# A change to a kernel

A Trainium2 kernel in Tile. Each change is traced through the code before it is run; then its result is given, and at the end why.

## The inputs

From the reference program:

~~~python
D_MODEL = 1024
BATCH = 1
SEQ = 128
DEPTH = 1
DEC_BATCH = 1
DEC_SEQ = 1024
PAST_LEN = 128
GRID_W = 64
CHUNK = 128
D_G = 1024
G_HEADS = 8
G_DIM = D_G // G_HEADS
D_RNN = 1024
LRU_HEADS = 16
LRU_DIM = D_RNN // LRU_HEADS
CONV_W = 4
CONV_PAD_L = 2
LRU_C = 8.0
D_FF = 4 * D_MODEL
N_MOD = 6
EPS = 1e-6
SPLITS = [D_G, 2 * D_G, 2 * D_G + D_RNN, 2 * D_G + 2 * D_RNN, 2 * D_G + 2 * D_RNN + D_MODEL]
IN_COLS = 2 * D_G + 2 * D_RNN + 2 * D_MODEL
kernel_name = "hybrid_gmlp_rglru_diffusion_step"
_drawn_inputs = setup_inputs
def setup_inputs(seed: int = 0) -> dict:
    key = jax.random.key(seed)
    ks = jax.random.split(key, 32)
    nrm = lambda k, s, sc: jax.random.normal(k, s, jnp.float32) * sc
    p_lam = jax.random.uniform(ks[20], (DEPTH, 2, D_RNN), jnp.float32, 0.9, 0.999)
    return {
        'x_prompt': nrm(ks[0], (BATCH, SEQ, D_MODEL), 1.0),
        'x_sample': nrm(ks[1], (DEC_BATCH, DEC_SEQ, D_MODEL), 1.0),
        'state_lru': nrm(ks[2], (DEC_BATCH, DEPTH, 2, D_RNN), 0.5),
        'c': nrm(ks[3], (DEC_BATCH, D_MODEL), 1.0),
        'c_ctx': nrm(ks[4], (D_MODEL,), 1.0),
        'w_ada': nrm(ks[5], (DEPTH, D_MODEL, N_MOD * D_MODEL), 0.5 * D_MODEL ** -0.5),
        'b_ada': nrm(ks[6], (DEPTH, N_MOD * D_MODEL), 0.01),
        'g_pre_mix': 1.0 + nrm(ks[7], (DEPTH, D_MODEL), 0.05),
        'g_post_mix': 1.0 + nrm(ks[8], (DEPTH, D_MODEL), 0.05),
        'g_pre_mlp': 1.0 + nrm(ks[9], (DEPTH, D_MODEL), 0.05),
        'g_post_mlp': 1.0 + nrm(ks[10], (DEPTH, D_MODEL), 0.05),
        'w_in': nrm(ks[11], (DEPTH, D_MODEL, IN_COLS), D_MODEL ** -0.5),
        'g_sgu': 1.0 + nrm(ks[12], (DEPTH, D_G), 0.05),
        'w_sp': nrm(ks[13], (DEPTH, G_HEADS, CHUNK, CHUNK), CHUNK ** -0.5),
        'b_sp': 1.0 + nrm(ks[14], (DEPTH, G_HEADS, CHUNK), 0.05),
        'conv_w': nrm(ks[15], (DEPTH, CONV_W, D_RNN), CONV_W ** -0.5),
        'conv_b': nrm(ks[16], (DEPTH, D_RNN), 0.01),
        'w_ra': nrm(ks[17], (DEPTH, 2, LRU_HEADS, LRU_DIM, LRU_DIM), LRU_DIM ** -0.5),
        'b_ra': nrm(ks[18], (DEPTH, 2, D_RNN), 0.1),
        'w_ri': nrm(ks[19], (DEPTH, 2, LRU_HEADS, LRU_DIM, LRU_DIM), LRU_DIM ** -0.5),
        'b_ri': nrm(ks[21], (DEPTH, 2, D_RNN), 0.1),
        'lam': jnp.log(p_lam) - jnp.log1p(-p_lam),
        'w_br_g': nrm(ks[22], (DEPTH, D_G, D_MODEL), D_G ** -0.5),
        'w_br_r': nrm(ks[23], (DEPTH, D_RNN, D_MODEL), D_RNN ** -0.5),
        'w_out': nrm(ks[24], (DEPTH, D_MODEL, D_MODEL), D_MODEL ** -0.5),
        'w_ff1': nrm(ks[25], (DEPTH, D_MODEL, D_FF), D_MODEL ** -0.5),
        'w_ff2': nrm(ks[26], (DEPTH, D_FF, D_MODEL), D_FF ** -0.5),
    }
def setup_inputs(seed=0):
    import zlib
    import numpy as np
    out = dict(_drawn_inputs(seed))
    spreads = {}
    factors = {'state_lru': 7.429,
     'g_post_mix': 4.33,
     'g_pre_mlp': 3.628,
     'g_post_mlp': 4.108,
     'g_sgu': 7.947,
     'b_sp': 8.0,
     'b_ra': 2.868}
    for name, (base, spread) in spreads.items():
        noise = np.random.default_rng([zlib.crc32(name.encode()), seed]).standard_normal(out[name].shape)
        drawn = base * np.exp(spread * noise) if base else spread * noise
        out[name] = __import__('jax').numpy.asarray(drawn.astype(out[name].dtype))
    for name, factor in factors.items():
        out[name] = (out[name] * factor).astype(out[name].dtype)
    return out
~~~

## The kernel

This version passes the check below. Parts that the changes do not touch are left out, as marked.

~~~python
from contextlib import ExitStack
import concourse.bass as bass
import concourse.tile as tile
from concourse import mybir
from concourse._compat import with_exitstack
from concourse.bass_isa import ReduceOp
F32 = mybir.dt.float32
F32R = mybir.dt.float32r
AF = mybir.ActivationFunctionType
ALU = mybir.AluOpType
PSUM = bass.MemoryType.PSUM
P = 128
D = 1024
KT = D // P
NS = 1024
NP = 128
NT = NS + NP
NTT = NT // P
CW = 384
NC3 = NT // CW
SLOTS = 48
V_CW, V_CB, V_BG, V_LAM, V_H0 = 0, 32, 40, 72, 88
V_GPM, V_GSG, V_C, V_GPL, V_BADA = 104, 112, 120, 136, 144
NV = 192
@with_exitstack
def tile_layer(ctx: ExitStack, tc: tile.TileContext, x, vec, rows, bsp, w_spT, ident_in, w_ada1, w_ada, w_in, w_gate,
               w_br_g, w_br_r, w_out, w_ff1, w_ff2, y_p, y_s, st_out):
    nc = tc.nc
    pe, act, dve, pool, sp = nc.tensor, nc.scalar, nc.vector, nc.gpsimd, nc.sync
    ctx.enter_context(tc.manual_schedule())
    cp = ctx.enter_context(tc.tile_pool(name="cp", bufs=1))
    up = ctx.enter_context(tc.tile_pool(name="up", bufs=SLOTS))
    cnt = [0]
    def U(name, dt=F32, shape=(P, NT)):
        cnt[0] += 1
        return up.tile(list(shape), dt, tag="u", name=f"{name}_{cnt[0]}")
    def C(name, shape, dt=F32):
        return cp.tile(list(shape), dt, tag=name, name=name)
    def f32(t):
        return t.bitcast(F32)
    def split(src, name, shape=(P, NT), eng=None):
        hi, lo = U(name + "h", F32R, shape), U(name + "l", F32R, shape)
        act.activation(hi, src, AF.Copy)
        (eng or dve).tensor_tensor(lo, src, f32(hi), op=ALU.subtract)
        return hi, lo
    def chunks(ap):
        return ap.rearrange("p (c n) -> p c n", c=NC3)
    d_mr = [tc.dram_tile([P, NT], F32, name=f"d_mr{j}") for j in range(KT)]
    d_yr = [tc.dram_tile([P, NT], F32, name=f"d_yr{j}") for j in range(KT - 1)]
    d_ta = [tc.dram_tile([P, NT], F32, name=f"d_ta{j}") for j in range(KT)]
    d_tb = [tc.dram_tile([P, NT], F32, name=f"d_tb{j}") for j in range(KT)]
    d_x1 = [tc.dram_tile([P, D], F32, name=f"d_xa{t}") for t in range(NTT)]
    d_mod = [[tc.dram_tile([1, D], F32, name=f"d_mod{m}{v}") for v in range(2)] for m in range(4)]
    V = C("V", [P, NV])
    ident = C("ident", [P, P])
    sp.dma_start(V, vec)
    sp.dma_start(ident, ident_in)
    expo = C("expo", [P, 16])
    pool.memset(expo, -0.5)
    sil = C("sil", [P, KT, 2])
    tmp16 = C("tmp16", [P, KT, 2])
    cv = V[:, V_C:V_C + 16].rearrange("p (v k) -> p k v", v=2)
    act.activation(tmp16, cv, AF.Tanh, scale=0.5)
    dve.scalar_tensor_tensor(sil, tmp16, 1.0, cv, op0=ALU.add, op1=ALU.mult)
    dve.tensor_scalar(sil, sil, 0.5, None, op0=ALU.mult)
    def rsqrt_mean(dst, ss, eps):
        pool.tensor_scalar(ss, ss, 1.0 / D, eps, op0=ALU.mult, op1=ALU.add)
        pool.tensor_tensor(dst, ss, expo[:, :dst.shape[-1]], op=ALU.pow)
    w_in_cols = {"u": 0, "xr": 16, "gr": 24, "ga": 32, "gb": 40}
    stream = []
    for j in range(KT):
        stream += [("xr", j), ("gr", j)] + ([("gb", j - 1)] if j else [])
    stream += [("gb", KT - 1)] + [("ga", j) for j in range(4)]
    stream += [("br", j) for j in range(KT)]
    stream += [("ga", j) for j in range(4, KT)]
    stream += [("u", j) for j in range(KT)]
    stream += [("bg", j) for j in range(KT)]
    stream += [("f1", j) for j in range(32)]
    def wsrc(kind, j):
        if kind in w_in_cols:
            return w_in[w_in_cols[kind] + j]
        return {"br": w_br_r, "bg": w_br_g, "f1": w_ff1}[kind][j]
    wraw, wconv, wopen = {}, {}, {}
    wpos = [0]
    def w_load(i):
        if i < len(stream) and i not in wraw:
            t = U("wr", F32, (P, D))
            sp.dma_start(t, wsrc(*stream[i]))
            wraw[i] = t
    def w_hi(i, eng=None):
        if i < len(stream) and i not in wconv:
            w_load(i)
            raw = wraw.pop(i)
            wraw[i] = None
            hi, lo = U("wh", F32R, (P, D)), U("wl", F32R, (P, D))
            if eng is None:
                act.activation(hi, raw, AF.Copy)
            else:
                eng.tensor_copy(hi, raw)
            wconv[i] = (hi, lo)
            wopen[i] = raw
    def w_lo(i, eng=None):
        if i in wopen:
            hi, lo = wconv[i]
            (eng or dve).tensor_tensor(lo, wopen.pop(i), f32(hi), op=ALU.subtract)
    def w_convert(i):
        w_hi(i)
        w_lo(i)
    def w_next(kind, j, ahead=True, load=True):
        i = wpos[0]
        assert stream[i] == (kind, j), (stream[i], kind, j)
        w_convert(i)
        wpos[0] += 1
        if load:
            w_load(i + 1)
            w_load(i + 2)
        if ahead:
            w_convert(i + 1)
        return wconv.pop(i)
    def kmm(ps, W, X, k, passes, cs=range(NC3)):
        for p in passes:
            w, v = ((W[0], 0), (W[0], 1), (W[1], 0))[p]
            for c in cs:
                pe.matmul(ps(c), w[:, k * P:(k + 1) * P], X[k][v](c), start=k == 0 and p == 0, stop=k == KT - 1 and p == 2)
    def colmm(ps, W, X, cs=range(NC3), ks=range(KT), between=None, at=()):
        n = 0
        for k in ks:
            for p in range(3):
                kmm(ps, W, X, k, (p,), cs)
                n += NC3
                if between is not None and n in at:
                    next(between)
    def acc(t):
        return lambda c: t[:, c * CW:(c + 1) * CW]
# ... lines 135 to 141 left out
    sils = U("sils", F32R, (P, KT, P))
    act.activation(sils, silp, AF.Copy)
    dve.tensor_tensor(tmp16, sil, f32(sils[:, :, 0:2]), op=ALU.subtract)
    act.activation(sils[:, :, 2:4], tmp16, AF.Copy)
    xt, wa = [], {}
    for t in range(NTT):
        xt.append(U("x", F32, (P, D)))
        sp.dma_start(xt[t], x[t * P:(t + 1) * P, :])
    def ada1_load(g):
        for k in range(KT):
            wa[g, k] = U("wa", F32, (P, D))
            sp.dma_start(wa[g, k], w_ada1[g, k])
    ada1_load(0)
    def ada1_split(g, k, eng=None):
        return split(wa.pop((g, k)), "wa", (P, D), eng)
    def ada1_whole(k, pm):
        w = wa.pop((0, k))
        for q in range(2):
            pe.matmul(pm[q], silp[:, k, :], w[:, q * 512:(q + 1) * 512], start=k == 0, stop=False)
    def ada1(k, pm, w):
        for q in range(2):
            for i in range(2):
                pe.matmul(pm[q], sils[:, k, :], w[i][:, q * 512:(q + 1) * 512], start=k == 0 and i == 0,
                          stop=k == KT - 1 and i == 1)
    def ada1_rows(pm):
        mrow = U("mrow", F32, (4, 2, 512))
        dve.tensor_copy(mrow[:, 0, :], pm[0][:4, :])
        act.activation(mrow[:, 1, :], pm[1][:4, :], AF.Copy)
        return mrow
    def ada1_cols(g, mrow, pmt):
        for i in range(8):
            pe.transpose(pmt[:, i * 4:i * 4 + 4], mrow[:, i // 4, i % 4 * P:(i % 4 + 1) * P], ident[:4, :4])
        o = A1B1.rearrange("p (m g k) v -> p m g k v", m=2, g=2)[:, :, g]
        pt = pmt[:, :32].rearrange("p (m k w v) -> p m k w v", m=2, k=4, w=2)
        bias = V[:, V_BADA:V_BADA + 16].rearrange("p (m g k) -> p m g k", m=2, g=2)[:, :, g]
        dve.tensor_tensor(o, pt[:, :, :, 0], bias.unsqueeze(3).to_broadcast([P, 2, 4, 2]), op=ALU.add)
        dve.tensor_tensor(o, o, pt[:, :, :, 1], op=ALU.add)
        gain = V[:, V_GPM + g * 4:V_GPM + g * 4 + 4].unsqueeze(2).to_broadcast([P, 4, 2])
        dve.scalar_tensor_tensor(o[:, 1], o[:, 1], 1.0, gain, op0=ALU.add, op1=ALU.mult)
    spl, e1, s1, s2, q1, sp2, sp4n, states = (
        C(n, [P, 16]) for n in ("spl", "e1", "s1", "s2", "q1", "sp2", "sp4n", "states"))
    hbg = C("hbg", [P, 32])
    def small():
# ... lines 185 to 202 left out
    pq = pqs.enter_context(tc.tile_pool(name="pq", bufs=2, space=PSUM, reuse_waits="tile"))
    def P1(name):
        cnt[0] += 1
        return pq.tile([P, 512], F32, tag="p1", name=f"{name}_{cnt[0]}")
    pm1 = [P1("pm") for q in range(2)]
    def warm_up(n):
        for i in range(n):
            pe.matmul(pm1[0], sils[:, 0, :], sils[:, :4, :].rearrange("p k n -> p (k n)"), start=True, stop=True)
    with tc.tile_pool(name="p0", bufs=2, space=PSUM, reuse_waits="tile") as p0:
        w_load(0)
# ... lines 213 to 215 left out
        def x_norm(t):
            act.activation(junk[:, :D], xt[t], AF.Square, accum_out=ss0[:, t:t + 1])
            rsqrt_mean(r0[:, t:t + 1], ss0[:, t:t + 1], 1e-6)
        def x_scale(t):
            dve.tensor_scalar(xt[t], xt[t], r0[:, t:t + 1], None, op0=ALU.mult)
        pts = {}
        def x_transpose(c, ks):
            for k in ks:
                pts[c, k] = p0.tile([P, CW], F32, tag="pt", name=f"pt{c}_{k}", bufs=4)
                for t in range(3):
                    pe.transpose(pts[c, k][:, t * P:(t + 1) * P], xt[3 * c + t][:, k * P:(k + 1) * P], ident)
        def x_evict(c, ks):
            for k in ks:
                o, pt = xT[k][:, c * CW:(c + 1) * CW], pts.pop((c, k))
                if k % 3 == 1:
                    act.activation(o, pt, AF.Copy)
                else:
                    dve.tensor_copy(o, pt)
        pm = [p0.tile([P, 512], F32, tag="pm", name=f"pm{q}", bufs=2) for q in range(2)]
# ... lines 235 to 239 left out
        x_transpose(*parts[0])
        xs = 4
        for i, part in enumerate(parts):
            new = i % 4 < 3 and xs < NTT
            if new:
                x_norm(xs)
            if i in (7, 9):
                ada1_whole((i - 7) // 2, pm)
# ... lines 248 to 250 left out
            if new:
                x_scale(xs)
                xs += 1
            if i in (9, 10):
                was[i - 5] = ada1_split(0, i - 5)
        del xt, junk
        for k in range(2, 4):
            ada1_whole(k, pm)
        for k in range(4, KT):
            if k not in was:
                was[k] = ada1_split(0, k)
            ada1(k, pm, was.pop(k))
        w_hi(0)
        w_lo(0, pool)
        w_hi(1)
        w_lo(1, pool)
        mrow = ada1_rows(pm)
        warm_up(6)
        pmt = p0.tile([P, CW], F32, tag="pt", name="pmt", bufs=4)
        ada1_cols(0, mrow, pmt)
        warm_up(9)
    with tc.tile_pool(name="pa", bufs=2, space=PSUM, reuse_waits="tile") as pa:
        bank3 = [0]
        def P3(name):
            cnt[0] += 1
            bank3[0] ^= 1
            return pa.tile([P, NC3, 512], F32, tag=f"p3{bank3[0]}", name=f"{name}_{cnt[0]}", bufs=1)
        def pc(t):
            return lambda c: t[:, c, :CW]
        hT, X = [], []
        def modulate(k):
            h, hi, lo = xT[k], U("hh", F32R), U("hl", F32R)
            for v, s in ((0, slice(0, NS)), (1, slice(NS, NT))):
                A, B = A1[:, k, v:v + 1], B1[:, k, v:v + 1]
                for c in (slice(0, CW), slice(CW, NS)) if (k, v) == (0, 0) else (s,):
                    act.activation(hi[:, c], h[:, c], AF.Identity, scale=A, bias=B)
                dve.tensor_scalar(h[:, s], h[:, s], A, B, op0=ALU.mult, op1=ALU.add)
            dve.tensor_tensor(lo, h, f32(hi), op=ALU.subtract)
            xT[k] = None
            hT.append((hi, lo))
            X.append((acc(hi), acc(lo)))
        W0, W1 = w_next("xr", 0, ahead=False, load=False), w_next("gr", 0, ahead=False, load=False)
        px, pg = P3("xr"), P3("gr")
        def ada1_step(ks):
            for k in ks:
                ada1(k, pm1, ada1_split(1, k, pool if k % 2 else None))
        both = ((px, W0), (pg, W1))
        modulate(0)
        modulate(1)
        def k_both(k):
            for passes in ((0, 2), (1,)):
                for ps, W in both:
                    kmm(pc(ps), W, X, k, passes)
# ... lines 304 to 306 left out
        modulate(2)
        colmm(pc(px), W0, X, ks=(2,))
        ada1_step((4, 5))
        modulate(3)
        ada1_step((6, 7))
        mrow = ada1_rows(pm1)
        colmm(pc(pg), W1, X, ks=(2,))
        ada1_cols(1, mrow, P1("pmt"))
        w_load(2)
        w_load(3)
        modulate(4)
        colmm(pc(px), W0, X, ks=(3,))
        colmm(pc(pg), W1, X, ks=(3,))
        k_both(4)
        del mrow, silp, sils, pm
        for k in range(5, KT):
            modulate(k)
            colmm(pc(px), W0, X, ks=(k,))
            colmm(pc(pg), W1, X, ks=(k,))
        del W0, W1
        w_convert(2)
        def gate_hi(j):
            raw = U("gwr", F32, (P, 512))
            sp.dma_start(raw, w_gate[j])
            w = U("gw", F32R, (P, 1024))
            pool.tensor_copy(w[:, :512], raw)
            return raw, w
        def gate_lo(raw, w):
            dve.tensor_tensor(w[:, 512:], raw, f32(w[:, :512]), op=ALU.subtract)
            return w
        def col_matmul(kind, j, between=None, at=(), ahead=False):
            W = w_next(kind, j, ahead=ahead)
            ps = P3(kind)
            colmm(pc(ps), W, X, between=between, at=at)
            return ps
        def xr_evict(ps):
            xr = U("xr")
            act.activation(chunks(xr), ps[:, :, :CW], AF.Copy)
            return xr
        def conv(j, xr):
            xc = U("xc")
            w = lambda k: V[:, V_CW + k * 8 + j:V_CW + k * 8 + j + 1]
            dve.tensor_scalar(xc, xr, w(2), V[:, V_CB + j:V_CB + j + 1], op0=ALU.mult, op1=ALU.add)
            for s, e in ((0, NS), (NS, NT)):
                for k, d in ((0, -2), (1, -1), (3, 1)):
                    a, b = max(s, s - d), min(e, e - d)
                    dve.scalar_tensor_tensor(xc[:, a:b], xr[:, a + d:b + d], w(k), xc[:, a:b], op0=ALU.mult, op1=ALU.add)
            return xc
        def gates(j, gw, xs):
            th = []
            def steps():
                for d in range(2):
                    th.extend([U("th"), U("th")])
                    for h in range(2):
                        ps = P3("g")
                        bank3[0] ^= 1
                        i = d * 2 + h
                        for w in range(2):
                            for c in range(NC3):
                                pe.matmul(ps[:, c, :CW], gw[:, w * 512 + i * P:w * 512 + (i + 1) * P], acc(xs[h])(c),
                                          start=w == 0, stop=w == 1)
                        col = (d * KT + j) * 2 + h
                        o = slice(h * 64, h * 64 + 64)
                        for g in range(2):
                            q = slice(g * 64, g * 64 + 64)
                            act.activation(chunks(th[2 * d + (g ^ h)][o, :]), ps[q, :, :CW], AF.Tanh, scale=0.5,
                                           bias=hbg[q, col:col + 1])
                        yield
            return th, steps()
        def head_hi(xc, xs, h):
            o = slice(h * 64, h * 64 + 64)
            act.activation(xs[h][o, :], xc[o, :], AF.Copy)
        def head_lo(xc, xs):
            for h in range(2):
                o, r = slice(h * 64, h * 64 + 64), slice(64 - h * 64, 128 - h * 64)
                dve.tensor_tensor(xs[h][r, :], xc[o, :], f32(xs[h][o, :]), op=ALU.subtract)
        def decay_tanh(j, th, d):
            tp = U("tp")
            c = slice(d * 8 + j, d * 8 + j + 1)
            act.activation(tp, th[2 * d], AF.Tanh, scale=sp2[:, c], bias=sp2[:, c])
            return tp
        def decay_exp(j, th, d):
            c = slice(d * 8 + j, d * 8 + j + 1)
            act.activation(th[2 * d], th[2 * d], AF.Exp, scale=sp4n[:, c], bias=sp4n[:, c])
        def decay(th, tps):
            for d in range(2):
                a = th[2 * d]
                dve.scalar_tensor_tensor(a, a, 1.0, tps[d], op0=ALU.add, op1=ALU.mult)
                dve.tensor_scalar(a, a, -1.0, 1.0, op0=ALU.mult, op1=ALU.add)
        def norm_act(tps):
            ms = [U("m") for d in range(2)]
            for d in range(2):
                act.activation(ms[d], tps[d], AF.Sqrt, scale=0.25)
            return ms
        def scan(j, d, xc, th, m):
            a, thi = th[2 * d], th[2 * d + 1]
            dve.scalar_tensor_tensor(m, m, 2.5e-7, xc, op0=ALU.max, op1=ALU.mult)
            dve.scalar_tensor_tensor(m, thi, 1.0, m, op0=ALU.add, op1=ALU.mult)
            dve.scalar_tensor_tensor(m, a, 1.0, m, op0=ALU.add, op1=ALU.mult)
            for s, e in ((0, NS), (NS, NT)):
                init = V[:, V_H0 + d * 8 + j:V_H0 + d * 8 + j + 1] if s == 0 else 0.0
                o, aa, bb = thi[:, s:e], a[:, s:e], m[:, s:e]
                if d:
                    o, aa, bb = o[:, ::-1], aa[:, ::-1], bb[:, ::-1]
                dve.tensor_tensor_scan(o, aa, bb, init, op0=ALU.mult, op1=ALU.add)
            last = NS if d else NT - 1
            pool.tensor_copy(states[:, d * 8 + j:d * 8 + j + 1], thi[:, last:last + 1])
        def finish(j, th):
            h = th[1]
            dve.tensor_tensor(h, h, th[3], op=ALU.add)
            y = U("yr")
            dve.tensor_tensor(y, h, gg.pop(j), op=ALU.mult)
            if j + 1 < KT:
                sp.dma_start(d_yr[j], y)
            else:
                yr[j] = y
        def gelu(ps):
            gg = U("gg")
            act.activation(chunks(gg), ps[:, :, :CW], AF.Gelu_apprx_tanh)
            return gg
        def gate_tanh(ps, name):
            t = U(name)
            act.activation(chunks(t), ps[:, :, :CW], AF.Tanh, scale=0.5)
            return t
        def gb_tanh(j, ps):
            sp.dma_start(d_tb[j], gate_tanh(ps, "tb"))
        def ga_tanh(j, ps):
            sp.dma_start(d_ta[j], gate_tanh(ps, "ta"))
        yr, yrs = {}, []
        warm = C("warm", [P, 1])
        pool.memset(warm, 0.0)
        gg, xcs = {}, {}
        def yr_load(js):
            for j in js:
                yr[j] = U("yrl")
                sp.dma_start(yr[j], d_yr[j])
        def yr_split(js):
            for j in js:
                yrs.append(split(yr.pop(j), "yr"))
        raw, gw = gate_hi(0)
        w_hi(3)
        w_lo(3)
        small()
        gate_lo(raw, gw)
        xr = xr_evict(px)
        gg[0] = gelu(pg)
        del px, pg
        xc = conv(0, xr)
        xs = [U("xs", F32R), U("xs", F32R)]
        for h in range(2):
            head_hi(xc, xs, h)
        head_lo(xc, xs)
        pgr = prev = steps = late = None
        def inner(steps, j, th, tps, nxt):
            next(steps)
            if nxt:
                head_hi(*nxt, 0)
            yield
            next(steps)
            if nxt:
                head_hi(*nxt, 1)
            yield
            for s in steps:
                yield
        for j in range(KT + 1):
            more = j + 1 < KT
            kx, kg = (("xr", j + 1), ("gr", j + 1)) if more else (("gb", j), ("ga", 0)) if j < KT else (("ga", 1), ("ga", 2))
            px = col_matmul(*kx, between=steps, at=(12, 30))
            if prev:
                xcp, thp, tps = prev
                for d in range(2):
                    tps.append(decay_tanh(j - 1, thp, d))
                for d in range(2):
                    decay_exp(j - 1, thp, d)
            if more:
                xr = xr_evict(px)
                xcn = conv(j + 1, xr)
                del xr
                nxt = xcn, [U("xs", F32R), U("xs", F32R)]
            else:
                if j < KT:
                    gb_tanh(j, px)
                else:
                    ga_tanh(1, px)
                nxt = None
            if prev:
                ms, tpp = norm_act(tps), tps
            act.activation(warm, warm, AF.Gelu_apprx_tanh)
            if j < KT:
                th, steps = gates(j, gw, xs)
                steps = inner(steps, j, th, [], nxt)
                del xs
            else:
                steps = None
            del px
            pgr = col_matmul(*kg, between=steps, at=(30, 54))
            if more:
                gg[j + 1] = gelu(pgr)
                w_convert(wpos[0])
            else:
                ga_tanh(kg[1], pgr)
            del pgr
            if late:
                finish(*late)
                late = None
            if prev:
                decay(thp, tpp)
                scan(j - 1, 0, xcp, thp, ms[0])
                del tpp
            if more:
                raw, gw = gate_hi(j + 1)
                pgb = col_matmul("gb", j)
                gb_tanh(j, pgb)
                del pgb
            i = wpos[0]
            w_hi(i)
            w_lo(i)
            w_hi(i + 1)
            if more:
                gate_lo(raw, gw)
                del raw
                head_lo(*nxt)
            w_lo(i + 1)
            if prev:
                scan(j - 1, 1, xcp, thp, ms[1])
                late = j - 1, thp
                del xcp, thp, ms
            if j == KT - 1:
                yr_load(range(3))
                yr_split(range(3))
            if j < KT:
                prev = xc, th, []
                del th
            if more:
                xc, xs = nxt
            del nxt
        yr_load(range(3, KT - 1))
        finish(*late)
        del xc, prev, gw, xcn, steps, late, tps
        yr_split(range(3, KT - 1))
        ga_tanh(3, col_matmul("ga", 3))
        yr_split((KT - 1,))
        pst = P1("pst")
        pe.transpose(pst[:16, :P], states, ident)
        sto = C("sto", [16, P])
        act.activation(sto, pst[:16, :P], AF.Copy)
        sp.dma_start(st_out, sto)
        rowt = {}
        def ada_load(m, k):
            raw = U("wa", F32, (P, D))
            sp.dma_start(raw, w_ada[k * P:(k + 1) * P, (2 + m) * D:(3 + m) * D])
            return raw
        ada_ready = {}
        ada_sums, ada_rows = [], []
        def ada_row():
            for m, v, t in ada_rows:
                sp.dma_start(d_mod[m][v], t[0:1, :])
            ada_rows.clear()
            if ada_sums:
                m, v, t = ada_sums.pop(0)
                o = U("adr", F32, (P, D))
                pool.partition_all_reduce(o, t, P, ReduceOp.add)
                ada_rows.append((m, v, o))
        def ada_steps():
            raws = [ada_load(0, k) for k in range(2)]
            yield
            for i in range(16):
                m = i // 4
                if i % 4 == 0:
                    a = [U("ada", F32, (P, D)) for v in range(2)]
                for k, raw in enumerate(raws):
                    for v in range(2):
                        sc = sil[:, i % 4 * 2 + k, v:v + 1]
                        if i % 4 == 0 and k == 0:
                            dve.tensor_scalar(a[v], raw, sc, None, op0=ALU.mult)
                        else:
                            dve.scalar_tensor_tensor(a[v], raw, sc, a[v], op0=ALU.mult, op1=ALU.add)
                raws, raw = None, None
# ... lines 585 to 587 left out
                if i < 15:
                    raws = [ada_load((i + 1) // 4, (i + 1) % 4 * 2 + k) for k in range(2)]
                yield
        ada = ada_steps()
        next(ada)
        wv = {}
        def wv_load(h, k):
            raw = U("wvr", F32, (P, 512))
            sp.dma_start(raw, w_in[48 + h * 4 + k // 2, :, (k % 2) * 512:(k % 2 + 1) * 512])
            w = U("wv", F32R, (P, 1024))
            act.activation(w[:, :512], raw, AF.Copy)
            dve.tensor_tensor(w[:, 512:], raw, f32(w[:, :512]), op=ALU.subtract)
            wv[h, k] = w
        Y = [(acc(h), acc(l)) for h, l in yrs]
        tbl = {}
        def tb_load(j):
            if j < KT:
                tbl[j] = U("tbl")
                sp.dma_start(tbl[j], d_tb[j])
        def ada_step():
            ada_row()
            next(ada, None)
        tb_load(0)
        for j in range(KT):
            W = w_next("br", j)
            tb_load(j + 1)
            ps = P3("br")
            colmm(pc(ps), W, Y)
            mr = U("mr")
            dve.scalar_tensor_tensor(chunks(mr), chunks(tbl.pop(j)), 1.0, ps[:, :, :CW], op0=ALU.add, op1=ALU.mult)
            sp.dma_start(d_mr[j], mr)
            ada_step()
            if j % 2 == 0:
                ada_step()
        del Y, yrs, mr
        def ga_matmul(j):
            W = w_next("ga", j)
            ps = P3("ga")
            colmm(pc(ps), W, X)
            ga_tanh(j, ps)
        ga_matmul(4)
        for k in range(KT):
            wv_load(0, k)
        ada_step()
        vt = []
        ssv, rv = C("ssv", [P, KT, NTT]), C("rv", [P, 16])
        for h in range(2):
            vt += [U("v", F32, (P, NTT, P)) for g in range(4)]
            for t in range(NTT):
                if h == 0 and t < KT:
                    wv_load(1, t)
                if h == 1 and t in (1, 4, 7):
                    ada_step()
                ps = P1("pv")
                for k in range(KT):
                    xh, xl = hT[k][0][:, t * P:(t + 1) * P], hT[k][1][:, t * P:(t + 1) * P]
                    pe.matmul(ps, xh, wv[h, k][:, :512], start=k == 0, stop=False)
                    pe.matmul(ps, xh, wv[h, k][:, 512:], start=False, stop=False)
                    pe.matmul(ps, xl, wv[h, k][:, :512], start=False, stop=k == KT - 1)
                for g in range(4):
                    act.activation(vt[h * 4 + g][:, t, :], ps[:, g * P:(g + 1) * P], AF.Gelu_apprx_tanh)
            for k in range(KT):
                del wv[h, k]
            for g in range(h * 4, h * 4 + 4):
                jk = U("jk", F32, (P, NTT, P))
                act.activation(jk, vt[g], AF.Square)
                dve.reduce_sum(ssv[:, g, :], jk, axis=mybir.AxisListType.X)
        ssum = C("ssum", [P, NTT])
        wsp = U("wsp", F32, (P, KT, P))
        sp.dma_start(wsp, w_spT)
        bspt = U("bsp", F32, (P, KT, P))
        sp.dma_start(bspt, bsp.to_broadcast([P, KT * P]).rearrange("p (g q) -> p g q", g=KT))
        for j in range(5, KT):
            ga_matmul(j)
            ada_step()
            if j == 5:
                dve.reduce_sum(ssum, ssv.rearrange("p g t -> p t g"), axis=mybir.AxisListType.X)
                rsqrt_mean(rv[:, :NTT], ssum, 1e-6)
            for g in range(3 * (j - 5), min(3 * (j - 4), KT)):
                dve.tensor_tensor(vt[g], vt[g], rv[:, :NTT].unsqueeze(2).to_broadcast([P, NTT, P]), op=ALU.mult)
        yg, ygs = [], []
        def yg_split(gs):
            for g in gs:
                ygs.append(split(yg[g], "yg"))
                yg[g] = None
        for g in range(KT):
            pss = P3("s")
            for n in range(NTT):
                pe.matmul(pss[:, n // 3, (n % 3) * P:(n % 3 + 1) * P], vt[g][:, n, :], wsp[:, g, :], start=True, stop=True)
            vt[g] = None
            s = U("s")
            act.activation(chunks(s), pss[:, :, :CW], AF.Copy, scale=V[:, V_GSG + g:V_GSG + g + 1])
            s3 = s.rearrange("p (n q) -> p n q", n=NTT)
            dve.tensor_tensor(s3, s3, bspt[:, g:g + 1, :].to_broadcast([P, NTT, P]), op=ALU.add)
            W = w_next("u", g)
            if g == KT - 1:
                yg_split(range(4))
            ps = P3("u")
            colmm(pc(ps), W, X)
            gu = U("gu")
            act.activation(chunks(gu), ps[:, :, :CW], AF.Gelu_apprx_tanh)
            dve.tensor_tensor(s, s, gu, op=ALU.mult)
            yg.append(s)
            del s, s3, gu
        del wsp, bspt, X, hT
        yg_split(range(4, KT))
        Y = [(acc(h), acc(l)) for h, l in ygs]
        GRP = ((0, 3), (3, 6), (6, 8))
        def KC(name):
            return [[[U(name + "h", F32R, (P, 3, CW)), U(name + "l", F32R, (P, 3, CW))] for c in range(NC3)] for g in range(3)]
        def kc(T, k, c, w):
            return T[k // 3][c][w][:, k % 3, :]
        wo = {}
        def wo_load(h, k):
            raw = U("wor", F32, (P, 512))
            sp.dma_start(raw, w_out[k * P:(k + 1) * P, h * 512:(h + 1) * 512])
            w = U("wo", F32R, (P, 1024))
            act.activation(w[:, :512], raw, AF.Copy)
            dve.tensor_tensor(w[:, 512:], raw, f32(w[:, :512]), op=ALU.subtract)
            wo[h, k] = w
        mg = [None] * 3
        mrl, tal = {}, {}
        def mr_load(j):
            mrl[j] = U("mrl")
            sp.dma_start(mrl[j], d_mr[j])
            tal[j] = U("tal")
            sp.dma_start(tal[j], d_ta[j])
        mr_load(0)
        for j in range(KT):
            last = j == KT - 1
            W = w_next("bg", j, ahead=not last, load=not last)
# ... lines 719 to 724 left out
            colmm(pc(ps), W, Y)
            t = tal.pop(j)
            dve.scalar_tensor_tensor(chunks(t), chunks(t), 1.0, ps[:, :, :CW], op0=ALU.add, op1=ALU.mult)
            dve.tensor_tensor(t, t, mrl.pop(j), op=ALU.add)
            if j % 3 == 0:
                mg[j // 3] = [[U("mgh", F32R, (P, 3, CW)), U("mgl", F32R, (P, 3, CW))] for c in range(NC3)]
            for c in range(NC3):
                act.activation(kc(mg, j, c, 0), acc(t)(c), AF.Copy)
                dve.tensor_tensor(kc(mg, j, c, 1), acc(t)(c), f32(kc(mg, j, c, 0)), op=ALU.subtract)
        del Y, ygs, t
    pqs.close()
    with tc.tile_pool(name="pb", bufs=8, space=PSUM, reuse_waits="tile") as pb:
        def P1(name):
            cnt[0] += 1
            return pb.tile([P, 512], F32, tag="p1", name=f"{name}_{cnt[0]}")
# ... lines 740 to 745 left out
        def grow(m, v):
            t, b, g = (U("grow", F32, (P, D)) for i in range(3))
            i = 0 if m == 0 else 1
            sp.dma_start(t, d_mod[m][v].to_broadcast([P, D]))
            sp.dma_start(b, rows[i:i + 1, :].to_broadcast([P, D]))
            sp.dma_start(g, rows[i + 2:i + 3, :].to_broadcast([P, D]))
            dve.tensor_tensor(t, t, b, op=ALU.add)
            dve.tensor_tensor(t, t, g, op=ALU.mult)
            return t
        sse, rse = C("sse", [P, 2 * NTT, 2]), C("rse", [P, 2 * NTT])
        h2 = [[None] * NC3 for _ in range(3)]
        def x_load(t):
            xx = U("xe", F32, (P, D))
            sp.dma_start(xx, x[t * P:(t + 1) * P, :])
            return xx
        xe = {0: x_load(0), 1: x_load(1)}
        def finish_e(t, xn):
            c, o = t // 3, (t % 3) * P
            v = 1 if t == NTT - 1 else 0
            if t % 3 == 0:
                for g in range(3):
                    h2[g][c] = [U("h2h", F32R, (P, 3, CW)), U("h2l", F32R, (P, 3, CW))]
            hf = U("h2f", F32, (P, KT, P))
            for g, (k0, k1) in enumerate(GRP):
                ps = P1("pt2")
                for k in range(k0, k1):
                    pe.transpose(ps[:, (k - k0) * P:(k - k0 + 1) * P], xn[:, k * P:(k + 1) * P], ident)
                for k in range(k0, k1):
                    act.activation(hf[:, k, :], ps[:, (k - k0) * P:(k - k0 + 1) * P], AF.Identity,
                                   scale=A2[v][:, k:k + 1], bias=B2[v][:, k:k + 1])
                dst = [h2[g][c][w][:, :k1 - k0, o:o + P] for w in range(2)]
                act.activation(dst[0], hf[:, k0:k1, :], AF.Copy)
                dve.tensor_tensor(dst[1], hf[:, k0:k1, :], f32(dst[0]), op=ALU.subtract)
        PRE = 2
        X2 = [((lambda c, k=k: kc(h2, k, c, 0)), (lambda c, k=k: kc(h2, k, c, 1))) for k in range(KT)]
        def pf(ps):
            return lambda c: ps[c][:, :CW]
        pend = None
        for t in range(NTT):
            c, o = t // 3, (t % 3) * P
            if t + 2 < NTT:
                xe[t + 2] = x_load(t + 2)
            ps = [P1("po"), P1("po")]
            jk = U("jk", F32, (P, D))
            if t == 0:
# ... lines 791 to 799 left out
            for h in range(2):
                for k in range(KT):
                    mh, ml = kc(mg, k, c, 0)[:, o:o + P], kc(mg, k, c, 1)[:, o:o + P]
                    w = wo[h, k]
                    pe.matmul(ps[h], mh, w[:, :512], start=k == 0, stop=False)
                    pe.matmul(ps[h], mh, w[:, 512:], start=False, stop=False)
                    pe.matmul(ps[h], ml, w[:, :512], start=False, stop=k == KT - 1)
                act.activation(jk[:, h * 512:(h + 1) * 512], ps[h], AF.Square, accum_out=sse[:, t, h:h + 1])
                if t == NTT - 1 and h == 0:
                    del w
                    for k in range(KT):
                        del wo[0, k]
                    for i in range(PRE):
                        w_convert(wpos[0] + i)
            if t % 3 == 2:
                for g in range(3):
                    mg[g][c] = None
            if t == NTT - 1:
                wo.clear()
                del w
            G = G1p if t == NTT - 1 else G1
            dve.tensor_tensor(sse[:, t, 0:1], sse[:, t, 0:1], sse[:, t, 1:2], op=ALU.add)
            rsqrt_mean(rse[:, t:t + 1], sse[:, t, 0:1], 4e-6)
            xx = xe.pop(t)
            for h in range(2):
                s = slice(h * 512, (h + 1) * 512)
# ... lines 826 to 838 left out
        for i in range(PRE):
            W = w_next("f1", i, ahead=False)
# ... lines 841 to 850 left out
        for W, ps in pre:
# ... lines 852 to 854 left out
        NH = 32
        accs = [None] * NTT
        ssf, rf, ssl = C("ssf", [P, NTT]), C("rf", [P, NTT]), C("ssl", [P, 2])
        def ff1(i):
            if i < PRE:
                ps = pre[i]
            else:
                W = w_next("f1", i)
                ps = [P1("pf") for c in range(NC3)]
                colmm(pf(ps), W, X2)
            f = U("f")
            for c in range(NC3):
                act.activation(f[:, c * CW:(c + 1) * CW], ps[c][:, :CW], AF.Relu)
            dve.tensor_tensor(f, f, f, op=ALU.mult)
            return split(f, "f")
        def w2_load(i):
            raw = U("w2r", F32, (P, D))
            sp.dma_start(raw, w_ff2[i * P:(i + 1) * P, :])
            hi, lo = U("w2h", F32R, (P, D)), U("w2l", F32R, (P, D))
            act.activation(hi, raw, AF.Copy)
            dve.tensor_tensor(lo, raw, f32(hi), op=ALU.subtract)
            return hi, lo
        x1l = {}
        def x1_load(t):
            x1l[t] = U("xl", F32, (P, D))
            sp.dma_start(x1l[t], d_x1[t])
        def norm_sum(t):
            a, u = accs[t], U("ag", F32, (P, D))
            jk = U("jk", F32, (P, D))
            act.activation(jk, a, AF.Square, accum_out=ssf[:, t:t + 1])
            rsqrt_mean(rf[:, t:t + 1], ssf[:, t:t + 1], 1e-6)
            dve.tensor_tensor(u, a, G2p if t == NTT - 1 else G2, op=ALU.mult)
            accs[t] = u
        def norm_out(t):
            u, xl = accs[t], x1l.pop(t)
            if t + 3 < NTT:
                x1_load(t + 3)
            dve.scalar_tensor_tensor(xl, u, rf[:, t:t + 1], xl, op0=ALU.mult, op1=ALU.add)
            sp.dma_start(y_p if t == NTT - 1 else y_s[t * P:(t + 1) * P, :], xl)
        def norm_last(t):
            a, xl, jk, u = accs[t], x1l.pop(t), U("jk", F32, (P, D)), U("ag", F32, (P, D))
            def half(h):
                s = slice(h * 512, (h + 1) * 512)
                act.activation(jk[:, s], a[:, s], AF.Square, accum_out=ssl[:, h:h + 1])
                dve.tensor_tensor(u[:, s], a[:, s], G2p[:, s], op=ALU.mult)
            def out():
                pool.tensor_tensor(ssf[:, t:t + 1], ssl[:, 0:1], ssl[:, 1:2], op=ALU.add)
                rsqrt_mean(rf[:, t:t + 1], ssf[:, t:t + 1], 1e-6)
                for h in range(2):
                    s = slice(h * 512, (h + 1) * 512)
                    dve.scalar_tensor_tensor(xl[:, s], u[:, s], rf[:, t:t + 1], xl[:, s], op0=ALU.mult, op1=ALU.add)
                    sp.dma_start(y_p[:, s], xl[:, s])
            return half, out
        def ff2(fs, ws, first=False, last=False):
            n = len(fs)
            blocks = ([(0, 1)] if last else [(0,), (1,)]) + [(t,) for t in range(2, NTT)]
# ... lines 911 to 939 left out
        def ff2_mm(ps, f, w, t, h, start, stop):
            fh, fl = (v[:, t * P:(t + 1) * P] for v in f)
            wh, wl = (v[:, h * 512:(h + 1) * 512] for v in w)
            pe.matmul(ps, fh, wh, start=start, stop=False)
            pe.matmul(ps, fh, wl, start=False, stop=False)
            pe.matmul(ps, fl, wh, start=False, stop=stop)
        groups = [(2 * i, 2 * i + 1) for i in range(14)] + [tuple(range(28, 32))]
        prev = None
# ... lines 948 to 963 left out
def kernel(**inputs):
# ... lines 965 to 967 left out
    I = {k: np.asarray(v) for k, v in inputs.items()}
    def ch(a):
        return a.reshape(-1, KT, P).transpose(2, 0, 1).reshape(P, -1)
    def cols(w):
        k, n = w.shape
        return w.reshape(k // P, P, n // P, P).transpose(2, 1, 0, 3).reshape(n // P, P, k)
# ... lines 974 to 994 left out
        ident=np.eye(P, dtype=np.float32),
# ... lines 996 to 1007 left out
    args = [nc.dram_tensor(k, a.shape, mybir.dt.from_np(a.dtype), kind="ExternalInput").ap() for k, a in arrays.items()]
    outs = (("y_p", (NP, D)), ("y_s", (NS, D)), ("st_out", (16, P)))
    args += [nc.dram_tensor(n, s, F32, kind="ExternalOutput").ap() for n, s in outs]
# ... lines 1011 to 1015 left out
~~~

## The check

Each version is built for the chip and then run in the instruction-level simulator with its race detector on. The run must end, and the outputs must be finite and agree with the reference within bounds. A version can fail by a data race, a semaphore race, a deadlock, NaN or inf, wrong values, a read of memory that it has not written, or a refusal by the build. The simulator fills memory that was never written with NaN and refuses most reads of bytes that still belong to an earlier tile. Tile gives a tile its slot at its first write; tiles of one tag take their slots in the order in which the code first writes them, while other ready work may be reordered; a deadlock over slots is found when the kernel is built. The race detector takes semaphore waits and drains, with what follows from them, as order. Queue order serves between TensorE's matmuls and transposes, except in the row-tile case below; on another engine it does not order a compute instruction's write after an earlier compute instruction's read, whatever the distance. It also counts as data races, when nothing orders them, two engines on one PSUM bank and 32-partition quadrant, reads included; two matmuls from different row tiles of one tiling mode into one bank and quadrant; and two Pool instructions in which different Q7 cores both read or both write the same 16 partitions, the cores being counted from each operand's start partition. A wait on an engine's compute instruction covers its earlier compute instructions. Most reads of SBUF or PSUM bytes last written under another tensor's name are refused, padding included.

## Change 1, to the kernel above

~~~diff
--- before.py
+++ after.py
@@ -70,9 +70,9 @@
     stream = []
     for j in range(KT):
         stream += [("xr", j), ("gr", j)] + ([("gb", j - 1)] if j else [])
-    stream += [("gb", KT - 1)] + [("ga", j) for j in range(4)]
+    stream += [("gb", KT - 1)] + [("ga", j) for j in range(5)]
     stream += [("br", j) for j in range(KT)]
-    stream += [("ga", j) for j in range(4, KT)]
+    stream += [("ga", j) for j in range(5, KT)]
     stream += [("u", j) for j in range(KT)]
     stream += [("bg", j) for j in range(KT)]
     stream += [("f1", j) for j in range(32)]
@@ -334,7 +334,7 @@
         def gate_lo(raw, w):
             dve.tensor_tensor(w[:, 512:], raw, f32(w[:, :512]), op=ALU.subtract)
             return w
-        def col_matmul(kind, j, between=None, at=(), ahead=False):
+        def col_matmul(kind, j, between=None, at=(), ahead=True):
             W = w_next(kind, j, ahead=ahead)
             ps = P3(kind)
             colmm(pc(ps), W, X, between=between, at=at)
@@ -456,101 +456,83 @@
         for h in range(2):
             head_hi(xc, xs, h)
         head_lo(xc, xs)
-        pgr = prev = steps = late = None
-        def inner(steps, j, th, tps, nxt):
-            next(steps)
-            if nxt:
-                head_hi(*nxt, 0)
-            yield
-            next(steps)
-            if nxt:
-                head_hi(*nxt, 1)
-            yield
-            for s in steps:
-                yield
+        del xr
+        prev = None
+        fill = [("gb", KT - 1)] + [("ga", j) for j in range(5)]
+        def fill_mm(between=None, at=()):
+            kind, j = fill.pop(0)
+            return kind, j, col_matmul(kind, j, between=between, at=at)
+        def fill_tanh(kind, j, ps):
+            (gb_tanh if kind == "gb" else ga_tanh)(j, ps)
+        def fill_col(between=None, at=()):
+            fill_tanh(*fill_mm(between, at))
         for j in range(KT + 1):
             more = j + 1 < KT
-            kx, kg = (("xr", j + 1), ("gr", j + 1)) if more else (("gb", j), ("ga", 0)) if j < KT else (("ga", 1), ("ga", 2))
-            px = col_matmul(*kx, between=steps, at=(12, 30))
+            if more:
+                px = col_matmul("xr", j + 1)
+            else:
+                pfill = fill_mm()
             if prev:
-                xcp, thp, tps = prev
-                for d in range(2):
-                    tps.append(decay_tanh(j - 1, thp, d))
+                xcp, thp = prev
+                tps = [decay_tanh(j - 1, thp, d) for d in range(2)]
                 for d in range(2):
                     decay_exp(j - 1, thp, d)
+                ms = norm_act(tps)
+                act.activation(warm, warm, AF.Gelu_apprx_tanh)
             if more:
                 xr = xr_evict(px)
+                del px
+            else:
+                fill_tanh(*pfill)
+                del pfill
+            if prev:
+                decay(thp, tps)
+                scan(j - 1, 0, xcp, thp, ms[0])
+                del tps
+            steps = None
+            if j < KT:
+                th, steps = gates(j, gw, xs)
+                del xs
+            if more:
+                raw, gw = gate_hi(j + 1)
+                gg[j + 1] = gelu(col_matmul("gr", j + 1, between=steps, at=(42, 66)))
                 xcn = conv(j + 1, xr)
                 del xr
-                nxt = xcn, [U("xs", F32R), U("xs", F32R)]
+                gb_tanh(j, col_matmul("gb", j, between=steps, at=(18, 42)))
             else:
-                if j < KT:
-                    gb_tanh(j, px)
-                else:
-                    ga_tanh(1, px)
-                nxt = None
+                fill_col(steps, (42, 66) if steps else ())
+                if j == KT:
+                    yr_load(range(3, KT - 1))
+                fill_col(steps, (18, 42) if steps else ())
+                if j == KT:
+                    yr_split(range(3))
             if prev:
-                ms, tpp = norm_act(tps), tps
-            act.activation(warm, warm, AF.Gelu_apprx_tanh)
-            if j < KT:
-                th, steps = gates(j, gw, xs)
-                steps = inner(steps, j, th, [], nxt)
-                del xs
-            else:
-                steps = None
-            del px
-            pgr = col_matmul(*kg, between=steps, at=(30, 54))
-            if more:
-                gg[j + 1] = gelu(pgr)
-                w_convert(wpos[0])
-            else:
-                ga_tanh(kg[1], pgr)
-            del pgr
-            if late:
-                finish(*late)
-                late = None
-            if prev:
-                decay(thp, tpp)
-                scan(j - 1, 0, xcp, thp, ms[0])
-                del tpp
-            if more:
-                raw, gw = gate_hi(j + 1)
-                pgb = col_matmul("gb", j)
-                gb_tanh(j, pgb)
-                del pgb
-            i = wpos[0]
-            w_hi(i)
-            w_lo(i)
-            w_hi(i + 1)
+                scan(j - 1, 1, xcp, thp, ms[1])
+                finish(j - 1, thp)
+                del xcp, thp, ms
             if more:
                 gate_lo(raw, gw)
+                xsn = [U("xs", F32R), U("xs", F32R)]
+                for h in range(2):
+                    head_hi(xcn, xsn, h)
+                head_lo(xcn, xsn)
                 del raw
-                head_lo(*nxt)
-            w_lo(i + 1)
-            if prev:
-                scan(j - 1, 1, xcp, thp, ms[1])
-                late = j - 1, thp
-                del xcp, thp, ms
             if j == KT - 1:
                 yr_load(range(3))
-                yr_split(range(3))
             if j < KT:
-                prev = xc, th, []
+                prev = xc, th
                 del th
             if more:
-                xc, xs = nxt
-            del nxt
-        yr_load(range(3, KT - 1))
-        finish(*late)
-        del xc, prev, gw, xcn, steps, late, tps
-        yr_split(range(3, KT - 1))
-        ga_tanh(3, col_matmul("ga", 3))
-        yr_split((KT - 1,))
-        pst = P1("pst")
-        pe.transpose(pst[:16, :P], states, ident)
+                xc, xs = xcn, xsn
+                del xcn, xsn
+        del xc, prev, gw, steps
+        yr_split(range(3, KT))
         sto = C("sto", [16, P])
-        act.activation(sto, pst[:16, :P], AF.Copy)
-        sp.dma_start(st_out, sto)
+        def states_out():
+            pst = P1("pst")
+            pe.transpose(pst[:16, :P], states, ident)
+            act.activation(sto, pst[:16, :P], AF.Copy)
+            sp.dma_start(st_out, sto)
         rowt = {}
         def ada_load(m, k):
             raw = U("wa", F32, (P, D))
@@ -612,22 +594,24 @@
             W = w_next("br", j)
             tb_load(j + 1)
             ps = P3("br")
+            ada_step()
+            if j % 2 == 0:
+                ada_step()
             colmm(pc(ps), W, Y)
             mr = U("mr")
             dve.scalar_tensor_tensor(chunks(mr), chunks(tbl.pop(j)), 1.0, ps[:, :, :CW], op0=ALU.add, op1=ALU.mult)
             sp.dma_start(d_mr[j], mr)
-            ada_step()
-            if j % 2 == 0:
-                ada_step()
+            if j == 0:
+                states_out()
         del Y, yrs, mr
         def ga_matmul(j):
             W = w_next("ga", j)
             ps = P3("ga")
             colmm(pc(ps), W, X)
             ga_tanh(j, ps)
-        ga_matmul(4)
         for k in range(KT):
             wv_load(0, k)
+        ga_matmul(5)
         ada_step()
         vt = []
         ssv, rv = C("ssv", [P, KT, NTT]), C("rv", [P, 16])
@@ -636,7 +620,7 @@
             for t in range(NTT):
                 if h == 0 and t < KT:
                     wv_load(1, t)
-                if h == 1 and t in (1, 4, 7):
+                if h == 1 and t in (1, 3, 5, 7):
                     ada_step()
                 ps = P1("pv")
                 for k in range(KT):
@@ -657,13 +641,13 @@
         sp.dma_start(wsp, w_spT)
         bspt = U("bsp", F32, (P, KT, P))
         sp.dma_start(bspt, bsp.to_broadcast([P, KT * P]).rearrange("p (g q) -> p g q", g=KT))
-        for j in range(5, KT):
+        for j in range(6, KT):
             ga_matmul(j)
             ada_step()
-            if j == 5:
+            if j == 6:
                 dve.reduce_sum(ssum, ssv.rearrange("p g t -> p t g"), axis=mybir.AxisListType.X)
                 rsqrt_mean(rv[:, :NTT], ssum, 1e-6)
-            for g in range(3 * (j - 5), min(3 * (j - 4), KT)):
+            for g in range(4 * (j - 6), 4 * (j - 5)):
                 dve.tensor_tensor(vt[g], vt[g], rv[:, :NTT].unsqueeze(2).to_broadcast([P, NTT, P]), op=ALU.mult)
         yg, ygs = [], []
         def yg_split(gs):
~~~

### Trace

1. The diff, hunk by hunk.
 - `stream`: ga 0..4 now precede `br`; ga 5..7 follow it.
 - `col_matmul`: the default `ahead` becomes True, so column i+1's weights are converted inside `w_next` (tag "u").
 - Main loop: `inner` and `late` go. All four gate steps of j run inside trip j, at (42, 66) of gr and (18, 42) of gb. `decay`, `scan` d=0, `gate_hi`, `conv` and `finish` move. A `fill` list feeds the last two trips. PSUM tags p30/p31; U tiles th, xs, gw, yr.
 - `states_out` defers the states transpose (tag p1) to after br column 0.
 - br loop: `ada_step` moves before `colmm`.
 - `ga_matmul(5)` replaces `ga_matmul(4)` and follows the `wv_load` calls.
 - ada steps at t in (1, 3, 5, 7); ga loop 6..7; vt scaled four at a time.

2. Weight order. Does each `w_next` meet its assertion? Positions 0 and 1 are xr0, gr0. Trip j uses xr j+1, gr j+1, gb j, which is the stream's order. Trip 6 ends with gb6. Trip 7 pops gb7, ga0, ga1 from `fill`; trip 8 pops ga2, ga3, ga4. Six entries, six pops, then br0..7, ga5, ga6, ga7, u. All match. With `ahead`, indices 2 and 3 are already in `wconv` from `w_convert(2)` and `w_hi(3)`/`w_lo(3)`; `w_hi` skips them, and `wraw[i] = None` stops a reload. Each later index is converted once, hi then lo, before its pop.

3. Gate steps. `colmm` adds 3 per (k, p), so n takes 3, 6, ..., 72; 42, 66 and 18 are all hit. Each trip j < 8 therefore makes 2 + 2 = 4 `next` calls, and `steps()` yields exactly four times (d, h = 00, 01, 10, 11), so StopIteration cannot arise. Trip 7 gets its four through two `fill_col` calls; trip 8 passes None and (). All of `th` is written before `prev = xc, th` is read in the next trip: h=0 and h=1 together fill both 64-partition halves of each tile.

4. Does `gate_hi(j + 1)`, now ahead of the gate matmuls, swap the weights under them? `gates(j, gw, xs)` binds the old `gw` as a parameter before the rebinding, so the generator reads the old tile. The new one gets its low half from `gate_lo(raw, gw)` later in the same trip, before the next `gates`. Both halves of `w` are written before any gate matmul reads them.

5. PSUM tags. Say xr takes p3a, gr p3b. A gate tile flips to p3a and back; `xr_evict(px)` was issued earlier, so p3a's reader is already ahead. gb then takes p3a after the gate tile's two tanhs; its own gate tiles use p3b, after `gelu` read gr. The next xr takes p3b after the last gate tanh. Could the suspended generator's local `ps` keep p3b from xr? Tile makes a tile's release depend on its accessors, and all of those are issued by then. The 2 + 6 banks make 8, and `pst` at br column 0 finds `p1` free, since `pm1` and `pmt` have finished. The Trainium skill's PSUM page raises two engines on one bank and quadrant as a collision; here the tracked reader-to-writer dependence separates them.

6. Recurrence order. `tps`, `decay_exp`, `norm_act`, `decay`, scan 0: `norm_act` reads `tps` before `decay` consumes them, and `decay` reads the exponent in th[2d] after `decay_exp`. Scan 1 runs before `finish(j - 1, thp)`, so th[1] and th[3] both hold states. `finish` overwrites th[1] after Pool's `tensor_copy` into `states` reads it: different engines, and Tile tracks this write after read with a semaphore. `gg[j-1]` was made one trip earlier than `gg[j]`, and gg[7] in trip 6, popped in trip 8. Fine.

7. End of loop. `finish(6)` stores d_yr[6] in trip 7. `yr_load(range(3))` follows it; `yr_load(range(3, 7))` is in trip 8; `finish(7)` sets yr[7]. Then `yr_split(range(3))` and `yr_split(range(3, KT))` append 0..7 in order. The DRAM tiles carry the store-to-load dependence. For the names: `xs` is deleted in trip 7, `xc`, `prev`, `gw` and `steps` all exist at the final `del`, and `late`, `nxt` have no remaining printed use.

8. Could 48 slots lock? Main loop, gr of a middle trip, counting even references still held: hT 16, W 5, th 4 + 2 = 6, xc and xcp 2, ms 2, xs 2, gw/gw/raw 3, xr 1, gg 2 give 39; gg[j+1] and xcn raise it to 41 and then xr goes, and the two d=1 th tiles of gb make 42. In gb: 42 + 1 transient raw + tb = 44. The next trip's start, with old xs and gw held, reaches about 42. Trip 8 with yrl stays at 43 or less. No lock here.

9. br loop, the tighter place. At the moved `ada_step`: hT 16, Y 16, W(j) 2, W(j+1) 2, raw 1, tbl 2 = 39, plus 1 if mr is still held. The printed ada code adds raws 2, a new pair 2, one pending sum and one row: 46. The next `w_next` call sees the same ada state as before the change. Lines 585 to 587 of `ada_steps` are unseen, but unchanged. In the vt phase: 16 + 16 wv + 4 vt + 3 weights + 6 ada + 1 wvr = 46.

10. ada count. After the first `next(ada)`: 12 in br, 1, 4, then 2 = 19; before, 12 + 1 + 3 + 3 = 19. Sixteen finish the generator, and three remain to flush two sums and the last row: pop, pop with store, store. Complete.

11. vt scaling: j=6 covers 0..3, j=7 covers 4..7; rv is written at j=6 before the first use. `ga_matmul` 5, 6, 7 give d_ta its last tiles. `states_out` runs after trip 8's last `states` copy, and the PE transpose waits on Pool through tracked tiles; `sto` is written by ACT before its DMA.

12. Weighing. No counted order, name, index or slot breaks. The riskiest new access is the xr matmul writing the bank of the last gate tile; the tanhs issued within gb's column at n=42 close it. The remaining doubt is the slot total in the br loop. The forecast is a pass.

Verdict before the run: it passes the check (chance of passing: 88 in 100).

### Result

The version passed the check.

## Why change 1 passed

A near version read memory that it had not written, or went out of bounds:

~~~text
RuntimeError: Attempt to read data for sbuf tensor th_122_1041 (id: 135) accessed memory that's potentially conflicting with
  - xT_8_134 (line 36, id: 21)
~~~

From that version to this one:

~~~diff
--- before.py
+++ after.py
@@ -460,10 +460,17 @@
         prev = None
         fill = [("gb", KT - 1)] + [("ga", j) for j in range(5)]
+        def fill_mm(between=None, at=()):
+            kind, j = fill.pop(0)
+            return kind, j, col_matmul(kind, j, between=between, at=at)
+        def fill_tanh(kind, j, ps):
+            (gb_tanh if kind == "gb" else ga_tanh)(j, ps)
         def fill_col(between=None, at=()):
-            kind, j = fill.pop(0)
-            ps = col_matmul(kind, j, between=between, at=at)
-            (gb_tanh if kind == "gb" else ga_tanh)(j, ps)
+            fill_tanh(*fill_mm(between, at))
         for j in range(KT + 1):
             more = j + 1 < KT
+            if more:
+                px = col_matmul("xr", j + 1)
+            else:
+                pfill = fill_mm()
             if prev:
                 xcp, thp = prev
@@ -474,9 +481,9 @@
                 act.activation(warm, warm, AF.Gelu_apprx_tanh)
             if more:
-                px = col_matmul("xr", j + 1)
                 xr = xr_evict(px)
                 del px
             else:
-                fill_col()
+                fill_tanh(*pfill)
+                del pfill
             if prev:
                 decay(thp, tps)
@@ -489,13 +496,15 @@
             if more:
                 raw, gw = gate_hi(j + 1)
-                gg[j + 1] = gelu(col_matmul("gr", j + 1, between=steps, at=(42, 64)))
+                gg[j + 1] = gelu(col_matmul("gr", j + 1, between=steps, at=(42, 66)))
                 xcn = conv(j + 1, xr)
                 del xr
                 gb_tanh(j, col_matmul("gb", j, between=steps, at=(18, 42)))
             else:
-                fill_col(steps, (42, 64) if steps else ())
+                fill_col(steps, (42, 66) if steps else ())
                 if j == KT:
                     yr_load(range(3, KT - 1))
                 fill_col(steps, (18, 42) if steps else ())
+                if j == KT:
+                    yr_split(range(3))
             if prev:
                 scan(j - 1, 1, xcp, thp, ms[1])
@@ -511,5 +520,4 @@
             if j == KT - 1:
                 yr_load(range(3))
-                yr_split(range(3))
             if j < KT:
                 prev = xc, th
~~~

Each gate tile in `th` is written in two halves of 64 partitions, one per `h`, and only when `next(between)` runs. `colmm` raises `n` by `NC3` = 3 and calls `next` only at `n in at`, so `n` takes 3, 6, ..., 72. Change 1 uses `at=(42, 66)` for gr and `at=(18, 42)` for gb. All are multiples of 3, so each trip j < KT makes four `next` calls and the last step (d=1, h=1) writes the upper halves of `th[2]` and `th[3]` before the next trip reads them whole: `decay_tanh` and `decay_exp` read `th[2]`, and `scan` with d=1 reads `th[3]`.

The near version had `(42, 64)`. The value 64 is not a multiple of 3, so one `next` was lost, only three steps ran, and partitions 64 to 127 of `th[2]` and `th[3]` were never written. The message names a read of `th_122_1041` whose bytes still belong to `xT_8_134`, the tile that held the slot before. The reader is likely the d=1 `decay_tanh`; the message does not name the instruction.

The kernel before the change used `(12, 30)` and `(30, 54)`, also multiples of 3. The rule comes from the code, and the refusal of stale bytes from the stated check and the message. The other differing lines shown move work and do not supply the missing writes.

On a chip. No chip run of this version is shown, and a pass in the simulator leaves that open.

The trace in hindsight. The forecast was right. One detail is false: step 7 puts `yr_split(range(3))` after `finish(7)`, but in trip 8 the code calls it before `finish(j - 1, thp)`. That split takes only yr[0] to yr[2], which are loaded in trip 7, so the step's conclusion stands. Step 3 decided it: it listed `n` as 3, 6, ..., 72, found 42, 66 and 18 all hit, counted 2 + 2 = 4 `next` calls, and noted that both 64-partition halves of `th` are filled before the next trip. Step 12 ranked a PSUM bank reuse as riskiest, while the near version broke at the step count. Steps 9 and 10 lean on left-out lines of `ada_steps`. The pass settles the doubt over slots in the br loop, since a deadlock over slots is found when the kernel is built.

To carry over. When a generator that writes tiles is advanced at listed counter values, check that every listed value is one the counter actually takes, and that the calls add up to all its steps before the tiles are read.
